# A change to a kernel

A Trainium2 kernel in raw Bass. Each change is traced through the code before it is run; then its result is given, and at the end why.

## The inputs

From the reference program:

~~~python
D_MODEL = 1024
BATCH = 1
SEQ = 256
DEPTH = 1
HEAD_DIM = 64
SCALE = HEAD_DIM ** -0.5
NEG_INF = -1e30
EPS = 1e-6
A_GROUPS = ((128, 1), (512, 4), (2048, 16))
A_HEADS_PER_GROUP = 4
A_HEADS = A_HEADS_PER_GROUP * len(A_GROUPS)
A_WIDTH = A_HEADS * HEAD_DIM
A_OUT = A_HEADS_PER_GROUP * HEAD_DIM
A_BLOCK = max(w // d for w, d in A_GROUPS)
LRU_WIDTH = D_MODEL // 2
LRU_BLOCKS = 8
LRU_BLOCK_DIM = LRU_WIDTH // LRU_BLOCKS
CONV_WIDTH = 4
LRU_C = 8.0
C_HEADS = 8
C_WIDTH = C_HEADS * HEAD_DIM
MOBA_BLOCK = 256
MOBA_TOPK = 3
MOBA_Q_CHUNK = 32
REL_BUCKETS = 32
REL_MAX_DIST = 2048
REL_HEADS = A_HEADS + C_HEADS
FFN_HIDDEN = -(-8 * D_MODEL // (3 * 256)) * 256
IN_SIZES = (A_WIDTH, A_WIDTH, A_WIDTH, LRU_WIDTH, LRU_WIDTH, C_WIDTH, C_WIDTH, C_WIDTH, 3 * D_MODEL)
IN_COLS = sum(IN_SIZES)
DEPTH_2 = 2
ROPE_THETA = 10000.0
Q_BLOCK = 128
A_HEADS_2 = 8
A_KV_HEADS = 2
A_WINDOW = 128
B_HEADS = 4
IDX_HEADS = 4
IDX_DIM = 64
IDX_TOPK_MAX = 256
C_HEADS_2 = 4
C_NOPE = 64
def setup_inputs(seed=0):
    out = dict(first_inputs(seed))
    for name, value in second_inputs(seed + 1).items():
        if name != "x":
            out[name + "_2"] = value
    return out
def setup_inputs(seed=0):
    import zlib
    import numpy as np
    out = dict(_drawn_inputs(seed))
    spreads = {}
    factors = {'lru_ba': 8.0,
     'lru_bx': 6.514,
     'attn_sinks_2': 5.63,
     'c_q_norm_g_2': 4.216,
     'c_kv_norm_g_2': 8.0}
    for name, (base, spread) in spreads.items():
        noise = np.random.default_rng([zlib.crc32(name.encode()), seed]).standard_normal(out[name].shape)
        drawn = base * np.exp(spread * noise) if base else spread * noise
        out[name] = jnp.asarray(drawn.astype(out[name].dtype))
    for name, factor in factors.items():
        out[name] = (out[name] * factor).astype(out[name].dtype)
    return out
~~~

## The kernel

This version passes the check below. Parts that the changes do not touch are left out, as marked.

~~~python
import math
from contextlib import ExitStack
import numpy as np
import concourse.bass as bass
from concourse import mybir
F32 = mybir.dt.float32
F32R = mybir.dt.float32r
ALU = mybir.AluOpType
ACT = mybir.ActivationFunctionType
AX = mybir.AxisListType
P = 128
S = 256
TT = S // P
D = 1024
KD = D // P
NEG = -1e30
SEL = -3e38
HD = 64
# ... lines 19 to 27 left out
SCALE = HD ** -0.5
# ... lines 29 to 39 left out
TW = 2048
COL_TILES = [0, 3, 6, 1, 4, 7, 2, 5, 8] + list(range(9, 31))
N_COL = len(COL_TILES)
G_LATE = 28
T_PA, T_PB, T_PC, T_WO = 31, 32, 34, 36
T_FFN = 40
FFN_E = FFN // 256
T_L = T_FFN + 3 * FFN_E
L_TILES = 66
# ... lines 49 to 73 left out
        for part in range(parts_of(kind, e)):
# ... lines 75 to 85 left out
def moe_tile(l, kind, e, part=0):
# ... lines 87 to 94 left out
    count = 0
# ... lines 96 to 100 left out
    before = [m for m in range(n) if raw_slot(m) == raw_slot(n)]
    return before[-1] + 1 if before else 0
L_COLS = [4, 5, 6, 7, 0, 1, 2, 3]
L_WIDTHS = [min(256, IN2 - tile * 256) for tile in L_COLS]
J_COL = [0, 1, 2, 3, 4, 5, 7, 9]
# ... lines 106 to 119 left out
C_ID, C_MC, C_MA, C_CC, C_SS, C_CC16, C_SS16, C_TRI, C_G8 = 0, 128, 384, 640, 768, 896, 960, 1024, 1040
# ... lines 121 to 161 left out
def rows_of(ap, n=P):
    return bass.AP(ap.tensor, ap.offset, [[0, n]] + [list(x) for x in ap.ap])
class Chain:
    def __init__(self, eng, sem, base=0, per=0, turn=0):
        self.eng, self.sem, self.base, self.per, self.turn, self.n = eng, sem, base, per, turn, 0
    def __call__(self, ins, apart=None):
# ... lines 168 to 175 left out
def build(nc, I, out):
    with ExitStack() as ctx:
# ... lines 178 to 181 left out
        ps = ctx.enter_context(nc.psum_tensor("ps", [P, 8, 512], F32))
# ... lines 183 to 185 left out
        whi = sb("whi", [P, 3, TW], F32R)
        wlo = sb("wlo", [P, 3, TW], F32R)
        act_hi = sb("act_hi", [P, KD, S], F32R)
        act_lo = sb("act_lo", [P, KD, S], F32R)
# ... lines 190 to 195 stand in the diff
        pt = sb("pt", [P, 768])
# ... lines 197 to 202 left out
        def carve(at, *shape):
            n = int(np.prod(shape))
            assert at + n <= arena_w
            v = arena[:, at:at + n]
            if len(shape) == 2:
                return v.rearrange("p (a b) -> p a b", a=shape[0])
            if len(shape) == 3:
                return v.rearrange("p (a b c) -> p a b c", a=shape[0], b=shape[1])
            return v
        R1, R2, R3 = 0, 30 * 256, 50 * 256
# ... lines 213 to 219 left out
        qc = carve(R2 + 2048, 4, S)
        kc = carve(R2 + 3072, 4, S)
        vc = carve(R2 + 4096, TT, C_HEADS * HD)
# ... lines 223 to 229 stand in the diff
        gb = carve(R3 + 1040, LC, S)
# ... lines 231 to 248 left out
        o1 = o0 + 3072
        cn = carve(o1, TT, C_QR + C_KVR)
        q_c = carve(o1 + 768, TT, 384)
        kv_c = carve(o1 + 1536, TT, 512)
        kcat = carve(o1 + 2560, TT, 4, 96)
# ... lines 254 to 259 stand in the diff
        o2 = o1 + 7424
# ... lines 261 to 280 left out
        one_g = carve(m1 + 336, TT, 4)
        gates_t = carve(m1 + 344, TT, N_EXP)
        g4 = carve(m1 + 376, TT, 4)
        key = carve(m1 + 384, 4)
# ... lines 285 to 296 left out
        xt_hi, xt_lo = (x[:, 0:8, :].rearrange("p a b -> p (a b)").rearrange("p (t d) -> p t d", t=TT) for x in (mix_hi, mix_lo))
# ... lines 298 to 303 left out
        f_t = carve(R1 + 512, 512)
# ... lines 305 to 313 left out
        rstd = tiny(2)
# ... lines 315 to 336 left out
        g_col = sb("g_col", [P, 3 * KD])
# ... lines 338 to 343 left out
        hi_made, lo_made, tile_used = sem("hi_made"), sem("lo_made"), sem("tile_used")
        ring_free = sem("ring_free")
# ... lines 346 to 348 left out
        tr_full, tr_hi, tr_lo = sem("tr_full"), sem("tr_hi"), sem("tr_lo")
        var_ready, rstd_ready = sem("var_ready"), sem("rstd_ready")
        x_in, c_in, init_in, prm_in, lru_in, gln_in = ([sem("x_in0"), sem("x_in1")], sem("c_in"), sem("init_in"), sem("prm_in"),
                                                       sem("lru_in"), sem("gln_in"))
        g_in = sem("g_in")
        gmix_in, gmix_full, gmix_col, sq_sum, warm_rows, diag_set = (sem("gmix_in"), sem("gmix_full"), sem("gmix_col"), sem("sq_sum"),
                                                                     sem("warm_rows"), sem("diag_set"))
        k_full, k_hi, k_lo, x_added, gcol2 = sem("k_full"), sem("k_hi"), sem("k_lo"), sem("x_added"), sem("gcol2")
# ... lines 357 to 360 left out
        sc_full, l_ready, p_ready, pt_full, pt_ready, pv_full, o_ready = (
            sem("sc_full"), sem("l_ready"), sem("p_ready"), sem("pt_full"), sem("pt_ready"), sem("pv_full"), sem("o_ready"))
# ... lines 363 to 369 left out
        g_full, u_full, silu_done, t_ready, hid_h, hid_l = (
            sem("g_full"), sem("u_full"), sem("silu_done"), sem("t_ready"), sem("hid_h"), sem("hid_l"))
# ... lines 372 to 377 left out
        rt_full, rt_exp, sc_turned, one_ready, counted, ord_ready, put_ready = (
            sem("rt_full"), sem("rt_exp"), sem("sc_turned"), sem("one_ready"), sem("counted"), sem("ord_ready"), sem("put_ready"))
        xt_h, xt_l, xg_full, xg_h, xg_l = sem("xt_h"), sem("xt_l"), sem("xg_full"), sem("xg_h"), sem("xg_l")
# ... lines 381 to 391 left out
        def apart(eng, semaphore, value):
# ... lines 393 to 395 left out
            with eng.register() as awaited:
# ... lines 397 to 402 stand in the diff
                heads = [g * A_PER + i for g in range(A_GROUPS)]
# ... lines 404 to 462 left out
        def _(sp):
            def load(c, v, n, src):
# ... lines 465 to 473 left out
                sp.dma_start(d, src).then_inc(raw_in[raw_slot(c + 3 * v) if isinstance(v, int) else c % 3], 16)
            w_in = I["w_in"][0].rearrange("(k p) c -> p k c", p=P)
            for t in range(TT):
                sp.dma_start(x_tok[:, t, :], I["x"][0, t * P:(t + 1) * P, :]).then_inc(x_in[t], 16)
            for n, tile in enumerate(COL_TILES):
                load(n, 0, TW, w_in[:, :, tile * 256:(tile + 1) * 256])
            load(T_PA, 0, TW, I["p_a"][0].rearrange("(k p) c -> p k c", p=P))
            for j in range(2):
# ... lines 482 to 489 stand in the diff
            w_dn = I["w_down"][0].rearrange("(a k p) c -> a p k c", k=2, p=P)
# ... lines 491 to 503 left out
            def load_gate_up(n, row, k0, kk):
# ... lines 505 to 507 left out
                for i, w in enumerate(w_gate_up):
                    d = raw_of(n)[:, i * kk * 256:(i + 1) * kk * 256].rearrange("p (k c) -> p k c", k=kk)
                    sp.dma_start(d, w[row][:, k0:k0 + kk, :]).then_inc(raw_in[raw_slot(n)], 16)
            for l in range(LAYERS):
                t0 = T_L + l * L_TILES
                for n, tile in enumerate(L_COLS):
# ... lines 514 to 517 left out
                    if n == 6:
                        load(t0 + J_UKV, 0, 512, I["w_ukv_2"][l])
                for j in range(4):
# ... lines 521 to 526 stand in the diff
                sp.dma_start(ln_g, rows_of(I["ln2_g_2"][l])).then_inc(gln_in, 16)
                sp.dma_start(ln_b, rows_of(I["ln2_b_2"][l])).then_inc(gln_in, 16)
                sp.wait_ge(ord_ready, l + 1)
                first = {}
# ... lines 531 to 535 left out
                def gate_up(e, half):
                    kind = "AB"[half]
                    kk = 4 // parts_of(kind, e)
# ... lines 539 to 543 left out
                        load(moe_tile(l, "D", e, part), 0, 2 * c, w_d[row(e)][:, :, part * c:(part + 1) * c])
# ... lines 545 to 672 left out
        def _(pe):
            link = Chain(pe, pe_seq)
            def tile_ready(c, v=0):
                pe.wait_ge(lo_made, v * 3 + (c + 1))
            def three(o, ah, al, bh, bl, first, last):
                pe.matmul(o, ah, bh, start=first, stop=False)
                pe.matmul(o, ah, bl, start=False, stop=False)
                return pe.matmul(o, al, bh, start=False, stop=last)
            def cols_tile(c, v, bank, n, rows, parts=(0, 1)):
                tile_ready(c, v)
                s = c % 3
                wh = whi[:, s, 0:KD * n].rearrange("p (k c) -> p k c", k=KD)
                wl = wlo[:, s, 0:KD * n].rearrange("p (k c) -> p k c", k=KD)
                for part in parts:
                    m = slice(part * P, (part + 1) * P)
                    for k in range(KD):
                        f, g = k == 0, k == KD - 1
                        if rows:
                            o = ps[:, bank, part * 256:part * 256 + n]
                            last = three(o, act_hi[:, k, m], act_lo[:, k, m], wh[:, k, :], wl[:, k, :], f, g)
                        else:
                            o = ps[:, bank, part * 256:(part + 1) * 256]
                            last = three(o, wh[:, k, m], wl[:, k, m], act_hi[:, k, :], act_lo[:, k, :], f, g)
                if parts[-1] == 1:
                    last.then_inc(tile_used, 1)
            def down_tile(c, v, hi, lo, first, last):
                tile_ready(c, v)
                s = c % 3
                wh = whi[:, s, :].rearrange("p (k c) -> p k c", k=2)
                wl = wlo[:, s, :].rearrange("p (k c) -> p k c", k=2)
                for t in range(TT):
                    for half in range(2):
                        for k in range(2):
                            m, n = slice(t * P, (t + 1) * P), slice(half * 512, half * 512 + 512)
                            o = ps[:, 4 + 2 * t + half, :]
                            f, g = first and k == 0, last and k == 1
                            a, b, cc, d = hi[:, k, m], lo[:, k, m], wh[:, k, n], wl[:, k, n]
                            pe.matmul(o, a, cc, start=f, stop=False)
                            pe.matmul(o, a, d, start=False, stop=False)
                            x = pe.matmul(o, b, cc, start=False, stop=g)
                        if last and not (t and half):
                            x.then_inc(early_out, 1)
                x.then_inc(tile_used, 1)
            def turn(src, t, before):
                for half in range(2):
                    pe.wait_ge(tok_ready, before + 2 * t + half + 1)
                    for i in range(4):
                        k = 4 * half + i
                        x = pe.transpose(ps[:, 2 * t + half, i * P:(i + 1) * P], src[:, t, k * P:(k + 1) * P], ident)
                    x.then_inc(tr_full, 1)
# ... lines 723 to 740 left out
            def keep_warm(bank, n, rows=idle_rows):
                for _ in range(n):
                    pe.matmul(ps[:, bank, :].rearrange("p (a b) -> p a b", a=2), rows[:, 0, 0:P], rows, start=True, stop=True)
# ... lines 744 to 754 left out
            def values(u, n):
                pe.wait_ge(pt_ready, n + 1)
                if not (isinstance(n, int) and n < 2):
                    pe.wait_ge(o_ready, n - 1)
                o, kts = pv_at(u), u["w"] // P
                for i in range(u["n"]):
                    for kt in range(kts):
# ... lines 762 to 764 left out
                        else:
# ... lines 766 to 776 stand in the diff
                    o = ps[:, 4 + k // 2, (k % 2) * S + t * P:(k % 2) * S + (t + 1) * P]
# ... lines 778 to 788 stand in the diff
                wl = wlo[:, c % 3, :].rearrange("p (k c) -> p k c", k=KD)
                m = slice(0, P)
                o = ps[:, 0, 0:256]
                pe.wait_ge(hi_made, c + 1)
                for k in range(KD):
                    if k % 2 == 0:
                        pe.wait_ge(k_hi, pairs + k // 2 + 1)
# ... lines 796 to 804 left out
            for s in range(N_COL):
# ... lines 806 to 851 left out
                if s == 28:
                    pe.wait_ge(o_ready, 14)
                    pe.wait_ge(pt_ready, 14)
                    for q in range(6):
                        src = o_a[:, :, q * P:(q + 1) * P] if q < 2 else o_c[:, :, (q - 2) * P:(q - 1) * P]
                        for t in range(TT):
# ... lines 858 to 877 stand in the diff
            pe.wait_ge(p_read, 1)
            project(T_PC, (0, 1), 4, 6)
            project(T_PC + 1, (2, 3), 4, 6)
            pe.wait_ge(p_read, 3)
            for j in range(4):
# ... lines 883 to 891 stand in the diff
                    if first:
# ... lines 893 to 896 left out
                    if not first:
                        pe.wait_ge(t_ready, e)
# ... lines 899 to 905 stand in the diff
                with pe.Fori(2, count) as e:
                    gate_up(c0 - 1, v0 + e, e)
                    down(c0 + 1, v0 + e, e, False, False)
                down(c0 + 3 * count - 1, v0, count, False, True)
            experts(T_FFN, 0, FFN_E)
# ... lines 911 to 943 stand in the diff
                    x.then_inc(tb_full, 1)
                def tb_wait(b):
                    pe.wait_ge(tb_free, l * 9 + b)
                def pairs(c0, n):
                    return [h[:, t, c0 + i * P:c0 + (i + 1) * P] for i in range(n) for t in range(TT)]
                def doubled(which):
                    return [twice[which][:, t, :] for t in range(TT)]
# ... lines 951 to 957 stand in the diff
                    tile_ready(T_L + J_UQ, v)
                    s = (T_L + J_UQ) % 3
                    wh = whi[:, s, 0:768].rearrange("p (k c) -> p k c", k=2)
                    wl = wlo[:, s, 0:768].rearrange("p (k c) -> p k c", k=2)
# ... lines 962 to 965 left out
                    x.then_inc(tile_used, 1)
                def up_keys():
                    tile_ready(T_L + J_UKV, v)
                    s = (T_L + J_UKV) % 3
                    for t in range(TT):
# ... lines 971 to 977 stand in the diff
                turns(pairs(IQ, 2) + doubled(0))
# ... lines 979 to 1092 left out
                for half in range(2):
                    pe.wait_ge(tr_hi, l * 12 + 7 + half)
                    route(1, half, (0, 1))
                    pe.wait_ge(tr_lo, l * 12 + 7 + half)
                    x = route(1, half, (2,))
                x.then_inc(tile_used, 1)
                pe.wait_ge(rt_exp, l + 1)
                for t in range(TT):
                    x = pe.transpose(ps[:, 5, t * 16:(t + 1) * 16], gt_sb[:, t * P:(t + 1) * P], ident[0:16, 0:16])
                x.then_inc(sc_turned, 1)
# ... lines 1103 to 1116 stand in the diff
                        for q in range(3):
# ... lines 1118 to 1126 left out
                def half_hidden(kind, p):
                    e = MOE_SEQ[p]
                    parts = parts_of(kind, e)
                    kk = 4 // parts
                    xs_hi, xs_lo = (act_hi, act_lo) if wide(e) else (xg_hi, xg_lo)
                    for part in range(parts):
                        n = moe_tile(l, kind, e, part)
                        tile_ready(n)
                        wh = whi[:, n % 3, 0:TW // parts].rearrange("p (two k c) -> p two k c", two=2, k=kk)
                        wl = wlo[:, n % 3, 0:TW // parts].rearrange("p (two k c) -> p two k c", two=2, k=kk)
# ... lines 1137 to 1172 left out
                        n = moe_tile(l, "D", e, part)
# ... lines 1174 to 1198 left out
                    n = moe_tile(l, "D", MOE_SEQ[N_EXP - 1])
# ... lines 1200 to 1236 left out
                tile_ready(moe_tile(l, "D", MOE_SEQ[N_EXP - 1]))
# ... lines 1238 to 1246 left out
        def _(act):
# ... lines 1248 to 1290 left out
            for k in range(KD):
                act.wait_ge(k_full, k // 2 + 1)
                x = act.activation(act_hi[:, k, :], ps[:, 4 + k // 2, (k % 2) * S:(k % 2 + 1) * S], ACT.Copy, scale=g_col[:, k:k + 1])
                if k % 2:
                    x.then_inc(k_hi, 1)
            def sum_squares(nth):
                for t in range(TT):
                    for half in range(2):
# ... lines 1299 to 1309 stand in the diff
            def evac(s):
                act.wait_ge(tile_used, s + 1)
                ct = COL_TILES[s]
                src = ps[:, s % 2, :].rearrange("p (a b) -> p a b", a=2)
                if ct < 3:
                    dst = qa[:, 2 * ct:2 * ct + 2, :]
                elif ct < 6:
                    dst = ka[:, 2 * (ct - 3):2 * (ct - 3) + 2, :]
                elif ct < 9:
                    dst = va[:, :, (ct - 6) * 256:(ct - 5) * 256]
                elif ct < 11:
# ... lines 1321 to 1323 left out
                    dst = xbp[:, 2 * (ct - 9):2 * (ct - 9) + 2, 3:3 + S]
                elif ct < 13:
                    dst = gb[:, 2 * (ct - 11):2 * (ct - 11) + 2, :]
                elif ct < 15:
                    dst = qc[:, 2 * (ct - 13):2 * (ct - 13) + 2, :]
# ... lines 1329 to 1410 left out
            def experts(c0, v0, count):
                def silu(e, c, v):
                    act.wait_ge(tile_used, v * 3 + (c + 1))
# ... lines 1414 to 1424 stand in the diff
                hidden(0, None, 0)
                split_hi(c0 + 4, v0)
# ... lines 1427 to 1429 left out
                def body(e, last):
# ... lines 1431 to 1434 left out
                    if not last:
                        split_hi(c0 + 3, v0 + e)
                with act.Fori(2, count - 1) as e:
# ... lines 1438 to 1444 stand in the diff
                if l == 0:
# ... lines 1446 to 1452 stand in the diff
                act.dma_start(sinks, rows_of(I["attn_sinks_2"][l])).then_inc(lay_in, 16)
                act.dma_start(c_g[:, 0:C_QR], rows_of(I["c_q_norm_g_2"][l])).then_inc(lay_in, 16)
                act.dma_start(c_g[:, C_QR:C_QR + C_KVR], rows_of(I["c_kv_norm_g_2"][l])).then_inc(lay_in, 16)
                act.dma_start(rbias, rows_of(I["router_bias_2"])).then_inc(lay_in, 16)
                def evac_h(n):
                    act.wait_ge(tile_used, l * L_TILES + (T_L + J_COL[n] + 1))
                    c0, src = L_COLS[n] * 256, ps[:, (N_COL + n) % 2, :].rearrange("p (a b) -> p a b", a=2)
                    if c0 < AK:
                        dst = h[:, :, 0:512].rearrange("p t (j b d) -> p t j b d", b=2, d=HD)[:, :, :, c0 // 256, :]
                        src = src.rearrange("p a (j d) -> p a j d", d=HD)
                    else:
                        dst, src = h[:, :, c0:c0 + L_WIDTHS[n]], src[:, :, 0:L_WIDTHS[n]]
# ... lines 1465 to 1558 left out
                def hidden(p):
                    act.wait_ge(m_turned, l * 16 + p + 1)
                    n = 2 if wide(MOE_SEQ[p]) else 1
                    act.activation(hs_hi[:, 0:n, :, :].rearrange("p s c q -> p (s c q)"), ps[:, 2, 0:n * 256], ACT.Copy)\
                        .then_inc(m_hi2, 1)
# ... lines 1564 to 1567 left out
                    act.wait_ge(tile_used, moe_used(l, "D", e))
# ... lines 1569 to 1599 left out
        def _(dve):
            link = Chain(dve, dve_seq)
            def split_lo(c, v=0, n=TW):
                dve.wait_ge(hi_made, v * 3 + (c + 1))
                dve.tensor_tensor(wlo[:, c % 3, 0:n], raw_of(c, v)[:, 0:n], whi[:, c % 3, 0:n].bitcast(F32), ALU.subtract)\
                    .then_inc(lo_made, 1)
# ... lines 1606 to 1618 left out
            def half_of(half):
                return slice(half * 512, half * 512 + 512)
# ... lines 1621 to 1625 left out
                lk(dve.scalar_tensor_tensor(out=p, in0=scores_at(u), scalar=u["scale"], in1=u["bias"], op0=ALU.mult, op1=ALU.add))
# ... lines 1627 to 1636 left out
            def outs(u, n, lk):
# ... lines 1638 to 1645 left out
                r = spread(rden[:, slot, 0:m], 2, HD)
# ... lines 1647 to 1654 stand in the diff
            dve.wait_ge(gmix_full, 1)
            dve.tensor_copy(g_col[:, 0:KD], ps[:, 2, 0:KD]).then_inc(gmix_col, 1)
            dve.wait_ge(c_in, 16)
            for t in range(TT):
                dve.wait_ge(rstd_ready, t + 1)
                dve.tensor_scalar(diag[:, t, :], ident, rstd[:, t:t + 1], None, ALU.mult).then_inc(diag_set, 1)
            split_lo(0)
            dve.wait_ge(gmix_col, 1)
            for k in range(KD):
                dve.wait_ge(k_hi, k // 2 + 1)
# ... lines 1665 to 1774 left out
            def add_and_factor(used, nth):
# ... lines 1776 to 1779 left out
                def mean_square(t):
                    dve.wait_ge(sq_sum, 4 * nth - 2 + 2 * t + 2)
                    link(dve.tensor_tensor(var[:, t:t + 1], squares[:, 2 * t:2 * t + 1], squares[:, 2 * t + 1:2 * t + 2], ALU.add))
                    dve.tensor_scalar(var[:, t:t + 1], var[:, t:t + 1], 1.0 / D, EPS_RMS, ALU.mult, ALU.add).then_inc(var_ready, 1)
                def diagonal(t):
                    dve.wait_ge(rstd_ready, 2 * nth + t + 1)
                    dve.tensor_scalar(diag2[:, t, :], ident, rstd[:, t:t + 1], None, ALU.mult).then_inc(diag_set, 1)
# ... lines 1787 to 1790 left out
                add(1, 1)
# ... lines 1792 to 1801 stand in the diff
                        x.then_inc(k_lo, 1)
# ... lines 1803 to 1805 left out
            def experts(c0, v0, count):
                def product(e, c, v):
                    dve.wait_ge(tile_used, v * 3 + (c + 1))
                    if not (isinstance(e, int) and e == 0):
                        dve.wait_ge(hid_l, e)
                    up = ps[:, 1, :].rearrange("p (a b) -> p a b", a=2)
                    t3 = f_t.rearrange("p (a b) -> p a b", a=2)
# ... lines 1813 to 1822 stand in the diff
                hidden(0)
                split_lo(c0 + 4, v0)
# ... lines 1825 to 1827 left out
                def body(e, last):
# ... lines 1829 to 1832 left out
                    if not last:
                        split_lo(c0 + 3, v0 + e)
                with dve.Fori(2, count - 1) as e:
# ... lines 1836 to 1848 stand in the diff
                def split(j):
                    split_lo(T_L + j, v, L_SIZES.get(j, TW))
                def norm_stats(q, c0, n):
                    for t in range(TT):
# ... lines 1853 to 1860 left out
                        else:
# ... lines 1862 to 1872 stand in the diff
                split(5)
                dve.wait_ge(ring_free, l * 8 + (N_COL + 4))
# ... lines 1875 to 1921 left out
                def mix_turned(half):
                    for t in range(TT):
                        dve.wait_ge(tr_hi, (l * 3) * 4 + (2 * half + t + 1))
                        m = mix_lo[:, 4 * half:4 * half + 4, t * P:(t + 1) * P]
                        dve.tensor_tensor(m, ps[:, MIX_BANK[half][t], :].rearrange("p (k c) -> p k c", k=4),
                                          mix_hi[:, 4 * half:4 * half + 4, t * P:(t + 1) * P].bitcast(F32), ALU.subtract).then_inc(tr_lo, 1)
                nu = l * U_PER + U_L0
                for i in range(U_PER + 3):
# ... lines 1930 to 1935 left out
                    if i == U_PER + 1:
# ... lines 1937 to 1945 stand in the diff
                        dve.scalar_tensor_tensor(out=x_tok[:, t, c], in0=x_tok[:, t, c], scalar=rstd[:, t:t + 1], in1=ln_b[:, c],
                                                 op0=ALU.mult, op1=ALU.add).then_inc(tok_ready, 2 // parts)
# ... lines 1948 to 1953 left out
                for t in range(TT):
# ... lines 1955 to 1968 left out
                    dve.wait_ge(rstd_ready, l * 4 + 7 + t)
# ... lines 1970 to 1978 stand in the diff
                lk(dve.reciprocal(sc, sc))
# ... lines 1980 to 1999 left out
                lk(dve.tensor_tensor(gsum, gsum, cntg, ALU.max))
# ... lines 2001 to 2008 stand in the diff
                                            op0=ALU.mult, op1=ALU.add))
# ... lines 2010 to 2015 stand in the diff
                lk(dve.tensor_reduce(pos, place, AX.X, ALU.add))
# ... lines 2017 to 2048 left out
                def hidden(p):
                    dve.wait_ge(m_hi2, l * 16 + p + 1)
                    n = 2 if wide(MOE_SEQ[p]) else 1
                    w = lambda x: x[:, 0:n, :, :].rearrange("p s c q -> p (s c q)")
                    dve.tensor_tensor(w(hs_lo), ps[:, 2, 0:n * 256], w(hs_hi).bitcast(F32), ALU.subtract).then_inc(m_lo2, 1)
# ... lines 2054 to 2064 left out
                            dve.wait_ge(tile_used, moe_used(l, "D", MOE_SEQ[p]))
# ... lines 2066 to 2096 left out
                def add_out(t, half):
                    if t and half:
                        dve.wait_ge(tile_used, moe_used(l, "D", MOE_SEQ[N_EXP - 1]))
# ... lines 2100 to 2104 left out
                    add_out(0, half)
                spread_of(lk, 0, EPS_LN, False)
# ... lines 2107 to 2124 stand in the diff
        "p_b", "p_c", "w_out", "g_ffn", "w_gu", "w_down", "g_final", "w_in_2", "attn_sinks_2", "c_q_norm_g_2",
        "c_kv_norm_g_2", "w_uq_2", "w_ukv_2", "w_out_2", "ln1_g_2", "ln1_b_2", "w_router_2", "router_bias_2",
# ... lines 2127 to 2142 left out
~~~

## The check

Each version is built for the chip and then run in the instruction-level simulator with its race detector on. The run must end, and the outputs must be finite and agree with the reference within bounds. A version can fail by a data race, a semaphore race, a deadlock, NaN or inf, wrong values, a read of memory that it has not written, or a refusal by the build. The simulator fills memory that was never written with NaN and refuses most reads of bytes that still belong to an earlier tile. The race detector takes semaphore waits and drains, with what follows from them, as order. Queue order serves between TensorE's matmuls and transposes, except in the row-tile case below; on another engine it does not order a compute instruction's write after an earlier compute instruction's read, whatever the distance. It also counts as data races, when nothing orders them, two engines on one PSUM bank and 32-partition quadrant, reads included; two matmuls from different row tiles of one tiling mode into one bank and quadrant; and two Pool instructions in which different Q7 cores both read or both write the same 16 partitions, the cores being counted from each operand's start partition. A wait on an engine's compute instruction covers its earlier compute instructions. Most reads of SBUF or PSUM bytes last written under another tensor's name are refused, padding included.

## Change 1, to the kernel above

~~~diff
--- before.py
+++ after.py
@@ -190,6 +190,7 @@
         mix_hi = sb("mix_hi", [P, 10, S], F32R)
         mix_lo = sb("mix_lo", [P, 10, S], F32R)
         hid_hi, hid_lo = mix_hi[:, 8:10, :], mix_lo[:, 8:10, :]
+        hid2_hi, hid2_lo = mix_hi[:, 0:2, :], mix_lo[:, 0:2, :]
         x_tok = sb("x_tok", [P, TT, D])
         cst = sb("cst", [P, C_ALL])
         pbuf = sb("pbuf", [P, 2, 768])
@@ -223,7 +224,6 @@
         merged = carve(R2, KD, S)
         diag2 = carve(R2 + 2048, TT, P)
         squared = [carve(at, 512) for at in (R2 + 2304, R2 + 2816, R2 + 3328, R1 + 1536)]
-        g_fin = carve(R2 + 4096, D)
         LP = S + 4
         xbp = carve(R3, LC, LP)
         lru_th = gelu_t
@@ -254,6 +254,7 @@
         qc_t = carve(o1 + 3328, 4, S)
         twice = [carve(o1 + 3328, TT, P), carve(o1 + 10240, TT, P)]
         kc_t = carve(o1 + 4352, 4, S)
+        g_fin = carve(o1, D)
         ln_g = carve(o1 + 3328, D)
         ln_b = carve(o1 + 4352, D)
         mix_tok = carve(o1 + 5376, TT, D)
@@ -397,6 +398,10 @@
                 eng.reg_mov(awaited, value)
                 eng.wait_ge(c_in, 16)
                 eng.wait_ge(semaphore, awaited)
+        def turned_at(k, m, apart):
+            if apart and m.start:
+                return ps[:, 6 + k // 4, (k % 4) * P:(k % 4 + 1) * P]
+            return ps[:, 2 + k // 2, (k % 2) * S + m.start:(k % 2) * S + m.stop]
         def unit_first(u):
             if u < 8:
                 i, t = u // 2, 1 - u % 2
@@ -482,8 +487,6 @@
                 load(T_PB + j, 0, TW, I["p_b"][0].rearrange("(k p) c -> p k c", p=P)[:, :, j * 512:(j + 1) * 512])
             for j in range(2):
                 load(T_PC + j, 0, TW, I["p_c"][0].rearrange("(k p) c -> p k c", p=P)[:, :, j * 512:(j + 1) * 512])
-            sp.wait_ge(o_ready, 14)
-            sp.dma_start(g_fin, rows_of(I["g_final"])).then_inc(g_in, 16)
             for j in range(4):
                 load(T_WO + j, 0, TW, I["w_out"][0].rearrange("(a k p) c -> a p k c", k=2, p=P)[j])
             w_gu = I["w_gu"][0].rearrange("(k p) c -> p k c", p=P)
@@ -521,6 +524,8 @@
                     load(t0 + J_WO + j, 0, TW, w_o2[l * 4 + j])
                 load(t0 + J_RT, 0, 128, w_rt)
                 sp.wait_ge(o_ready, l * U_PER + (U_L0 + U_PER))
+                if l == 0:
+                    sp.dma_start(g_fin, rows_of(I["g_final"])).then_inc(g_in, 16)
                 sp.dma_start(ln_g, rows_of(I["ln1_g_2"][l])).then_inc(gln_in, 16)
                 sp.dma_start(ln_b, rows_of(I["ln1_b_2"][l])).then_inc(gln_in, 16)
                 sp.wait_ge(tok_ready, l * 8 + 4)
@@ -766,11 +771,12 @@
                             oo, f, g = o[:, i * HD:(i + 1) * HD], kt == 0, kt == kts - 1
                         x = pe.matmul(oo, pt[:, b * P:(b + 1) * P], u["v"][i][kt], start=f, stop=g)
                 x.then_inc(pv_full, 1)
+            pe.wait_ge(warm_rows, 1)
+            keep_warm(3, 12)
             pe.wait_ge(c_in, 16)
             pe.wait_ge(gmix_in, 16)
             pe.transpose(ps[:, 2, 0:KD], g_rows, ident[0:KD, 0:KD]).then_inc(gmix_full, 1)
-            pe.wait_ge(warm_rows, 1)
-            keep_warm(3, 5)
+            keep_warm(3, 6)
             for t in range(TT):
                 pe.wait_ge(diag_set, t + 1)
                 for k in range(KD):
@@ -778,11 +784,11 @@
                     x = pe.matmul(o, x_tok[:, t, k * P:(k + 1) * P], diag[:, t, :], start=True, stop=True)
                     if t == TT - 1 and k % 2:
                         x.then_inc(k_full, 1)
-            def turn_scaled(t, signal):
+            def turn_scaled(t, apart, signal):
                 for k in range(KD):
-                    o = ps[:, 2 + k // 2, (k % 2) * S + t * P:(k % 2) * S + (t + 1) * P]
+                    o = turned_at(k, slice(t * P, (t + 1) * P), apart)
                     x = pe.matmul(o, x_tok[:, t, k * P:(k + 1) * P], diag2[:, t, :], start=True, stop=True)
-                    if signal and k % 2:
+                    if signal and k % (4 if apart and t else 2) == (3 if apart and t else 1):
                         x.then_inc(k_full, 1)
             def first_tile(c, pairs):
                 wh = whi[:, c % 3, :].rearrange("p (k c) -> p k c", k=KD)
@@ -858,20 +864,23 @@
                             b = 2 * q + t
                             x = pe.transpose(ps[:, (2, 3, 6)[b // 4], (b % 4) * P:(b % 4 + 1) * P], src[:, t, :], ident)
                     x.then_inc(ot_full, 1)
-            def project(c, banks_, kk, k0):
+            def project(c, banks_, kk, k0, last_bank=None):
                 tile_ready(c)
                 w = TW // kk
                 wh = whi[:, c % 3, :].rearrange("p (k c) -> p k c", k=kk)
                 wl = wlo[:, c % 3, :].rearrange("p (k c) -> p k c", k=kk)
-                for ct in range(w // P):
+                order = range(w // P) if last_bank is None else list(range(2, w // P)) + [0, 1]
+                for ct in order:
+                    if last_bank is not None and ct == 0:
+                        pe.wait_ge(ring_free, last_bank)
                     o = ps[:, banks_[ct // 2], (ct % 2) * 256:(ct % 2) * 256 + 256]
                     m = slice(ct * P, (ct + 1) * P)
                     for k in range(kk):
                         x = three(o, wh[:, k, m], wl[:, k, m], mix_hi[:, k0 + k, :], mix_lo[:, k0 + k, :], k == 0, k == kk - 1)
                 x.then_inc(tile_used, 1)
-            pe.wait_ge(ring_free, N_COL)
+            pe.wait_ge(ring_free, N_COL - 1)
             pe.wait_ge(ot_lo, 3)
-            project(T_PA, (0, 1, 2, 3), 2, 0)
+            project(T_PA, (0, 1, 2, 3), 2, 0, N_COL)
             pe.wait_ge(hb_lo, 1)
             project(T_PB, (4, 5), 4, 2)
             project(T_PB + 1, (6, 7), 4, 2)
@@ -883,9 +892,10 @@
                 pe.wait_ge(m_lo, j // 2 + 1)
                 down_tile(T_WO + j, 0, act_hi[:, 2 * j:2 * j + 2, :], act_lo[:, 2 * j:2 * j + 2, :], j == 0, j == 3)
             for t in range(TT):
-                keep_warm(0, (6, 2)[t], mix_hi[:, 0:2, :])
+                if t == 0:
+                    keep_warm(0, 6, mix_hi[:, 0:2, :])
                 pe.wait_ge(diag_set, TT + t + 1)
-                turn_scaled(t, t == 1)
+                turn_scaled(t, False, t == 1)
             def experts(c0, v0, count):
                 def gate_up(c, v, e):
                     first = isinstance(e, int) and e == 0
@@ -899,7 +909,7 @@
                     cols_tile(c + 1, v, 1, 256, False)
                 def down(c, v, e, first, last):
                     pe.wait_ge(hid_l, e)
-                    down_tile(c, v, hid_hi, hid_lo, first, last)
+                    down_tile(c, v, hid2_hi if last else hid_hi, hid2_lo if last else hid_lo, first, last)
                 gate_up(c0, v0, 0)
                 gate_up(c0 - 1, v0 + 1, 1)
                 down(c0 + 1, v0 + 1, 1, True, False)
@@ -911,33 +921,29 @@
             for l in range(LAYERS):
                 v = l * (L_TILES // 3)
                 lk = link
-                for t in range(TT):
-                    if l == 0:
-                        keep_warm(0, (6, 0)[t])
+                if l == 0:
+                    keep_warm(0, 6)
+                    for t in range(TT):
                         pe.wait_ge(diag_set, 2 * TT + t + 1)
-                        if t:
-                            pe.wait_ge(k_lo, 12)
-                        turn_scaled(t, True)
-                        if t == 0:
-                            tile_ready(T_L)
-                            wh, wl = (x[:, T_L % 3, :].rearrange("p (k c) -> p k c", k=KD) for x in (whi, wlo))
-                            for k in range(KD):
-                                pe.wait_ge(k_lo, 8 + k // 2 + 1)
-                                three(ps[:, N_COL % 2, 0:256], act_hi[:, k, 0:P], act_lo[:, k, 0:P], wh[:, k, :], wl[:, k, :],
+                        turn_scaled(t, True, True)
+                    tile_ready(T_L)
+                    wh, wl = (x[:, T_L % 3, :].rearrange("p (k c) -> p k c", k=KD) for x in (whi, wlo))
+                    for t in range(TT):
+                        m = slice(t * P, (t + 1) * P)
+                        for k in range(KD):
+                            pe.wait_ge(k_lo, 8 + 4 * t + k // 2 + 1)
+                            x = three(ps[:, N_COL % 2, t * 256:(t + 1) * 256], act_hi[:, k, m], act_lo[:, k, m], wh[:, k, :], wl[:, k, :],
                                       k == 0, k == KD - 1)
-                        continue
-                    if t == 0:
-                        keep_warm(2, 20)
-                    turn(x_tok, t, l * 8 - 4)
-                    if t == 0:
-                        keep_warm(4, 8)
-                        pe.wait_ge(tr_lo, l * 12 - 2)
-                        cols_tile(T_L, v, N_COL % 2, L_WIDTHS[0], True, (0,))
-                cols_tile(T_L + 1, v, (N_COL + 1) % 2, L_WIDTHS[1], True, (0,))
-                if l == 0:
-                    pe.wait_ge(k_lo, 16)
+                    x.then_inc(tile_used, 1)
                 else:
+                    keep_warm(2, 4)
+                    turn(x_tok, 0, l * 8 - 4)
+                    keep_warm(4, 6)
+                    pe.wait_ge(tr_lo, l * 12 - 2)
+                    cols_tile(T_L, v, N_COL % 2, L_WIDTHS[0], True, (0,))
+                    turn(x_tok, 1, l * 8 - 4)
                     pe.wait_ge(tr_lo, l * 12)
+                    cols_tile(T_L, v, N_COL % 2, L_WIDTHS[0], True, (1,))
                 def turns(items, b0=2, k=P):
                     for b, src in enumerate(items):
                         x = pe.transpose(banks(b0, b0 + 2)[0:k, b * P:(b + 1) * P], src, ident)
@@ -951,7 +957,7 @@
                 def columns(n, parts=(0, 1)):
                     if n >= 2:
                         pe.wait_ge(ring_free, l * 8 + (N_COL + n - 1))
-                    cols_tile(T_L + J_COL[n], v, (N_COL + n) % 2, L_WIDTHS[n], True, (1,) if n < 2 else parts)
+                    cols_tile(T_L + J_COL[n], v, (N_COL + n) % 2, L_WIDTHS[n], True, parts)
                 def up_queries():
                     pe.wait_ge(idx_relu, l + 1)
                     pe.wait_ge(cn_lo, l + 1)
@@ -971,7 +977,7 @@
                         m = slice(t * P, (t + 1) * P)
                         x = three(ps[:, 6 + t, :], mix_hi[:, 2, m], mix_lo[:, 2, m], whi[:, s, 0:512], wlo[:, s, 0:512], True, True)
                     x.then_inc(tile_used, 1)
-                for n in range(3):
+                for n in range(1, 3):
                     columns(n)
                 columns(3, (0,))
                 pe.wait_ge(rope_done, l * 5 + 1)
@@ -1103,14 +1109,14 @@
                 keep_warm(7, 12)
                 pe.wait_ge(one_ready, l + 1)
                 ones, upper = cst[:, C_ONE:C_ONE + P], cst[:, C_UP:C_UP + P]
+                pe.matmul(ps[:, 5, 32:36], ones, one_g[:, 0, :], start=True, stop=False)
+                pe.matmul(ps[:, 5, 32:36], ones, one_g[:, 1, :], start=False, stop=True).then_inc(counted, 1)
                 pe.matmul(ps[:, 6, 0:8], upper, one_g.rearrange("p t g -> p (t g)"), start=True, stop=False)
-                pe.matmul(ps[:, 6, 4:8], ones, one_g[:, 0, :], start=False, stop=True)
-                pe.matmul(ps[:, 6, 8:12], ones, one_g[:, 0, :], start=True, stop=False)
-                pe.matmul(ps[:, 6, 8:12], ones, one_g[:, 1, :], start=False, stop=True).then_inc(counted, 1)
+                pe.matmul(ps[:, 6, 4:8], ones, one_g[:, 0, :], start=False, stop=True).then_inc(counted, 1)
                 xk_hi, xk_lo = (x.rearrange("p t (k d) -> p t k d", k=KD) for x in (xt_hi, xt_lo))
                 keep_warm(7, 10)
                 pe.wait_ge(put_ready, l + 1)
-                pe.wait_ge(xt_l, l * 2 + 2)
+                pe.wait_ge(xt_l, l * 3 + 3)
                 for k in range(KD):
                     if k == KD - 1:
                         pe.wait_ge(g4_l, l + 1)
@@ -1299,11 +1305,10 @@
                         act.wait_ge(x_added, 4 * nth - 4 + 2 * t + half + 1)
                         act.activation(squared[2 * t + half], x_tok[:, t, half * 512:half * 512 + 512], ACT.Square,
                                        accum_out=squares[:, 2 * t + half:2 * t + half + 1]).then_inc(sq_sum, 1)
-            def scaled_hi(g0, pairs, m):
+            def scaled_hi(g0, pairs, m, apart=False):
                 for k in range(KD):
-                    act.wait_ge(k_full, pairs + k // 2 + 1)
-                    x = act.activation(act_hi[:, k, m], ps[:, 2 + k // 2, (k % 2) * S + m.start:(k % 2) * S + m.stop], ACT.Copy,
-                                       scale=g_col[:, g0 + k:g0 + k + 1])
+                    act.wait_ge(k_full, pairs + k // (4 if apart and m.start else 2) + 1)
+                    x = act.activation(act_hi[:, k, m], turned_at(k, m, apart), ACT.Copy, scale=g_col[:, g0 + k:g0 + k + 1])
                     if k % 2:
                         x.then_inc(k_hi, 1)
             split_hi(1)
@@ -1414,11 +1419,11 @@
                     if not (isinstance(e, int) and e == 0):
                         act.wait_ge(t_ready, e)
                     act.activation(f_silu, ps[:, 0, :], ACT.Silu).then_inc(silu_done, 1)
-                def hidden(e, c, v):
+                def hidden(e, c, v, dst=hid_hi):
                     act.wait_ge(t_ready, e + 1)
                     if c is not None:
                         act.wait_ge(tile_used, v * 3 + (c + 1))
-                    act.activation(hid_hi, f_t.rearrange("p (a b) -> p a b", a=2), ACT.Copy).then_inc(hid_h, 1)
+                    act.activation(dst, f_t.rearrange("p (a b) -> p a b", a=2), ACT.Copy).then_inc(hid_h, 1)
                 silu(0, c0, v0)
                 split_hi(c0 + 2, v0)
                 split_hi(c0 + 3, v0)
@@ -1438,7 +1443,7 @@
                     body(e, False)
                 body(count - 1, True)
                 split_hi(T_L)
-                hidden(count - 1, c0 - 2, v0 + count)
+                hidden(count - 1, None, 0, hid2_hi)
             experts(T_FFN, 0, FFN_E)
             for l in range(LAYERS):
                 v = l * (L_TILES // 3)
@@ -1446,7 +1451,7 @@
                     split_hi(T_L + 1)
                     sum_squares(2)
                     for t in range(TT):
-                        scaled_hi(2 * KD, 8 + 4 * t, slice(t * P, (t + 1) * P))
+                        scaled_hi(2 * KD, 8 + 4 * t, slice(t * P, (t + 1) * P), True)
                 else:
                     turned_hi(l * 3 - 1, act_hi)
                     act.wait_ge(tok_ready, l * 8)
@@ -1647,8 +1652,8 @@
                 if u["one_bank"]:
                     src, r = (x.rearrange("p (b j) e -> p b j e", b=2) for x in (src, r))
                 dve.tensor_tensor(o, src, r, ALU.mult).then_inc(o_ready, 1)
-            dve.wait_ge(x_in[0], 16)
-            dve.tensor_copy(mix_hi[:, 8:10, :].rearrange("p a b -> p (a b)"), x_tok[:, 0, 0:512]).then_inc(warm_rows, 1)
+            link(dve.memset(pt[:, 0:512], 1.0))
+            dve.tensor_copy(mix_hi[:, 8:10, :].rearrange("p a b -> p (a b)"), pt[:, 0:512]).then_inc(warm_rows, 1)
             for t in range(TT):
                 dve.wait_ge(sq_sum, t + 1)
                 dve.tensor_scalar(var[:, t:t + 1], squares[:, t:t + 1], 1.0 / D, EPS_RMS, ALU.mult, ALU.add).then_inc(var_ready, 1)
@@ -1792,10 +1797,10 @@
                 diagonal(0)
                 mean_square(1)
                 return diagonal
-            def scaled_lo(g0, pairs, m):
+            def scaled_lo(g0, pairs, m, apart=False):
                 for k in range(KD):
-                    dve.wait_ge(k_hi, pairs + k // 2 + 1)
-                    x = dve.scalar_tensor_tensor(out=act_lo[:, k, m], in0=ps[:, 2 + k // 2, (k % 2) * S + m.start:(k % 2) * S + m.stop],
+                    dve.wait_ge(k_hi, pairs + (k // 4 * 2 + 2 if apart and m.start else k // 2 + 1))
+                    x = dve.scalar_tensor_tensor(out=act_lo[:, k, m], in0=turned_at(k, m, apart),
                                                  scalar=g_col[:, g0 + k:g0 + k + 1], in1=act_hi[:, k, m].bitcast(F32),
                                                  op0=ALU.mult, op1=ALU.subtract)
                     if k % 2:
@@ -1813,10 +1818,9 @@
                     s3 = f_silu.rearrange("p (a b) -> p a b", a=2)
                     dve.wait_ge(silu_done, e + 1)
                     dve.tensor_tensor(t3, up, s3, ALU.mult).then_inc(t_ready, 1)
-                def hidden(e):
+                def hidden(e, hi=hid_hi, lo=hid_lo):
                     dve.wait_ge(hid_h, e + 1)
-                    dve.tensor_tensor(hid_lo, f_t.rearrange("p (a b) -> p a b", a=2), hid_hi.bitcast(F32),
-                                      ALU.subtract).then_inc(hid_l, 1)
+                    dve.tensor_tensor(lo, f_t.rearrange("p (a b) -> p a b", a=2), hi.bitcast(F32), ALU.subtract).then_inc(hid_l, 1)
                 split_lo(c0 + 2, v0)
                 product(0, c0 + 1, v0)
                 split_lo(c0 + 3, v0)
@@ -1836,13 +1840,13 @@
                     body(e, False)
                 body(count - 1, True)
                 split_lo(T_L)
-                hidden(count - 1)
+                hidden(count - 1, hid2_hi, hid2_lo)
             experts(T_FFN, 0, FFN_E)
             split_lo(T_L + 1)
             diagonal = add_and_factor(T_L, 2)
-            scaled_lo(2 * KD, 8, slice(0, P))
             diagonal(1)
-            scaled_lo(2 * KD, 12, slice(P, S))
+            scaled_lo(2 * KD, 8, slice(0, P), True)
+            scaled_lo(2 * KD, 12, slice(P, S), True)
             def layer(l, last):
                 v = l * (L_TILES // 3)
                 lk = link
@@ -1862,11 +1866,6 @@
                             ins.then_inc(cn_var, 1)
                 split(2)
                 split(3)
-                if l == 0:
-                    dve.wait_ge(g_in, 16)
-                    for t in range(TT):
-                        dve.scalar_tensor_tensor(out=x_tok[:, t, :], in0=x_tok[:, t, :], scalar=rstd[:, t:t + 1], in1=g_fin,
-                                                 op0=ALU.mult, op1=ALU.mult)
                 split(4)
                 dve.wait_ge(ring_free, l * 8 + (N_COL + 3))
                 norm_stats(0, CQ, C_QR)
@@ -1937,9 +1936,14 @@
                         split(11)
                 split(12)
                 mix_turned(1)
+                if l == 0:
+                    dve.wait_ge(g_in, 16)
+                    for t in range(TT):
+                        lk(dve.scalar_tensor_tensor(out=x_tok[:, t, :], in0=x_tok[:, t, :], scalar=rstd[:, t:t + 1], in1=g_fin,
+                                                    op0=ALU.mult, op1=ALU.mult))
                 split(13)
-                def layer_norm(t, parts=2):
-                    for part in range(parts):
+                def layer_norm(t, parts=2, only=None):
+                    for part in range(parts) if only is None else only:
                         c = slice(part * D // parts, (part + 1) * D // parts)
                         lk(dve.scalar_tensor_tensor(out=x_tok[:, t, c], in0=x_tok[:, t, c], scalar=mv[:, t, 0:1], in1=ln_g[:, c],
                                                     op0=ALU.subtract, op1=ALU.mult))
@@ -1970,9 +1974,10 @@
                     layer_norm(t, 1 + t)
                 for half in range(2):
                     turned_lo_half(l * 3 + 1, 1, half)
-                for t in range(TT):
+                def rest_of(t, c):
                     dve.wait_ge(xt_h, l * 2 + t + 1)
-                    dve.tensor_tensor(xt_lo[:, t, :], x_tok[:, t, :], xt_hi[:, t, :].bitcast(F32), ALU.subtract).then_inc(xt_l, 1)
+                    dve.tensor_tensor(xt_lo[:, t, c], x_tok[:, t, c], xt_hi[:, t, c].bitcast(F32), ALU.subtract).then_inc(xt_l, 1)
+                rest_of(0, slice(0, D))
                 dve.wait_ge(sc_turned, l + 1)
                 sc, bi, _ = rt
                 lk(dve.tensor_scalar(sc, ps[:, 5, 0:32].rearrange("p (t e) -> p t e", t=TT), 1.0, None, ALU.add))
@@ -2001,8 +2006,9 @@
                 beaten(gsum, 2)
                 ranks(2, cntg)
                 dve.tensor_scalar(flat(one_g), cntg, 0.5, None, ALU.is_lt).then_inc(one_ready, 1)
-                dve.wait_ge(counted, l + 1)
-                lk(dve.scalar_tensor_tensor(out=key, in0=ps[:, 6, 8:12], scalar=4.0, in1=cst[:, C_G8:C_G8 + 4],
+                rest_of(1, half_of(0))
+                dve.wait_ge(counted, l * 2 + 1)
+                lk(dve.scalar_tensor_tensor(out=key, in0=ps[:, 5, 32:36], scalar=4.0, in1=cst[:, C_G8:C_G8 + 4],
                                             op0=ALU.mult, op1=ALU.add))
                 lk(dve.tensor_reduce(kmax, key, AX.X, ALU.max))
                 lk(dve.scalar_tensor_tensor(out=vec8, in0=cst[:, C_SGN:C_SGN + 8], scalar=kmax, in1=cst[:, C_G8:C_G8 + 8],
@@ -2010,6 +2016,8 @@
                 dve.tensor_scalar(vec8, vec8, 3, None, ALU.bitwise_and).then_inc(ord_ready, 1)
                 dve.wait_ge(ord_ready, l + 1)
                 lk(dve.scalar_tensor_tensor(out=at_g, in0=vec8[:, 0:4], scalar=1.0, in1=vec8[:, 0:4], op0=ALU.min, op1=ALU.add))
+                rest_of(1, half_of(1))
+                dve.wait_ge(counted, l * 2 + 2)
                 lk(dve.scalar_tensor_tensor(out=place, in0=spread(at_g, 1, TT), scalar=float(P),
                                             in1=ps[:, 6, 0:8].rearrange("p (t g) -> p t g", t=TT), op0=ALU.mult, op1=ALU.add))
                 lk(dve.tensor_tensor(place, place, one_g, ALU.mult))
@@ -2107,18 +2115,20 @@
                 add_out(1, 0)
                 dve.wait_ge(gln_in, l * 64 + 64)
                 dve.wait_ge(rstd_ready, l * 4 + 9)
-                layer_norm(0)
+                layer_norm(0, only=(0,) if last else (0, 1))
                 add_out(1, 1)
                 spread_of(lk, 1, EPS_LN, False)
-                if not last:
+                if last:
+                    layer_norm(0, only=(1,))
+                else:
                     for half in range(2):
                         turned_lo_half(l * 3 + 2, 0, half)
-                    split_lo(T_L + 1, v + L_TILES // 3)
                 dve.wait_ge(rstd_ready, l * 4 + 10)
                 layer_norm(1)
                 if not last:
                     for half in range(2):
                         turned_lo_half(l * 3 + 2, 1, half)
+                    split_lo(T_L + 1, v + L_TILES // 3)
             for l in range(LAYERS):
                 layer(l, l == LAYERS - 1)
 _INS = ["x", "rel_bias", "g_mix", "w_in", "conv_w", "conv_b", "lru_wa", "lru_ba", "lru_wx", "lru_bx", "lru_lam", "p_a",
~~~

### Trace

1. Hunks in order.
 - `hid2_hi/lo` alias `mix_hi/lo[:, 0:2]`.
 - `g_fin` moves from `R2 + 4096` to `o1`.
 - `turned_at` is new and uses banks 6 and 7 for t=1 when `apart` is set.
 - SP loses `wait_ge(o_ready, 14)`, and the `g_fin` DMA moves into layer 0.
 - The first warm-up moves earlier, fed by a memset of `pt`.
 - `turn_scaled` changes its `k_full` signals.
 - `project` gets a column order and a later `ring_free` wait.
 - The last `down` uses `hid2`.
 - The layer start turns both halves first and finishes tile `T_L` before the next; `columns` starts at 1.
 - `counted` becomes two increments, the counts moving to bank 5.
 - `xt_l` becomes three increments per layer.
 - ACT and DVE take matching changes in `scaled_hi`, `scaled_lo` and `hidden`.
 - The `g_fin` scaling moves late; `layer_norm` gets `only`; a `split_lo(T_L + 1, ...)` moves.

2. Last hidden. ACT `hidden(count - 1, None, 0, hid2_hi)` drops its `tile_used` wait. Could PE still read the target? The outstanding `down` reads `hid_hi`, slices 8:10, while the new target is slices 0:2. Earlier readers of 0:2 are `project(T_PA)` and `keep_warm(0, 6, mix_hi[:, 0:2, :])`. Both precede the gate tiles on PE, and `t_ready` follows a DVE wait on those tiles' `tile_used`. `mix_lo[:, 0:2]` is written by DVE after `hid_h`, on the same chain. PE reads `hid2` after `hid_l >= count`, and only the final call has `last` True. `f_t` is still ordered by `t_ready` and `hid_l`. The dropped wait guarded only the old buffer.

3. First warm-up. `link(dve.memset(pt[:, 0:512], 1.0))` is followed by the copy into `mix_hi[:, 8:10]`, which increments `warm_rows`. The link is the DVE chain used for dependent steps; its body is left out. PE waits `warm_rows` before `keep_warm(3, 12)`. Later writes to `pt` follow PE instructions, which come after that wait. DVE loses its `x_in[0]` wait: does anything read `x_tok` early? DVE's next step waits `sq_sum`, which ACT makes from `x_tok`; PE reads `x_tok` after `diag_set`, which depends on `rstd_ready`. Order holds transitively. Bank 3 is separate from bank 2 and from the targets 4 to 7.

4. `project(T_PA, (0,1,2,3), 2, 0, N_COL)`: w = 1024, eight ct, order 2..7, 0, 1. Tile s uses bank s % 2, so tile 30 is in bank 0 and tile 29 in bank 1. `ring_free >= 30` frees bank 1 for ct 2 and 3, and `ot_lo >= 3` frees banks 2 and 3. Before ct 0, PE waits `ring_free >= 31`, which frees bank 0. The increment lines are left out, but the layer's own `N_COL + n - 1` wait uses the same one-per-tile meaning. `tile_used` rides on the last matmul issued, ct 1, and TensorE completes matmuls in program order as the Trainium skill's TensorE page states.

5. Second scaled turn. `k_full` starts at 8. For t=0, k = 1, 3, 5, 7 signal 9..12; for t=1, k = 3 and 7 signal 13, 14. ACT waits `8 + k//2 + 1`, giving 9..12, then `12 + k//4 + 1`, giving 13 and 14. ACT raises `k_hi` to 12, then 16. DVE for t=1 waits 14 for k 0..3 and 16 for k 4..7, so ACT has left bank 6 or bank 7 when DVE enters it. For t=0 each bank holds one pair and DVE waits for that pair.

6. Are banks 4 to 7 free for those turns? They held the FFN output. `diag_set` is raised by `diagonal(...)`, which comes after `add(1, 1)` on DVE, so a wait on it covers the adds. `diagonal(1)` waits `rstd_ready >= 6`; moving it ahead of `scaled_lo` needs ACT to make the sums of squares behind that rstd before `scaled_hi`, and ACT calls `sum_squares(2)` first. The lines making rstd are left out; the first norm already needs both diagonals before any signal, since only t=1 signals there.

7. `T_L` in layer 0: both t go to bank 31 % 2 = 1, columns t*256, with waits `k_lo >= 9..12` and 13..16. The second group's start clears bits after the first group is complete, so no sum is lost. `tile_used` rises once. `columns(1)` uses bank 0 without a ring wait: the last silu read it before `hid_l >= count`. `columns(2)` waits `ring_free >= 32`, the evacuation of `T_L`. For l=1, `turn(x_tok, 0)` uses banks 0 and 1, `tr_lo >= 10` precedes part 0, `turn(x_tok, 1)` uses banks 2 and 3, and `tr_lo >= 12` precedes part 1, which increments `tile_used`.

8. Moved `split_lo(T_L + 1, next)`: can it deadlock? DVE first needs `tr_hi` of t=1, which needs `turn(x_tok, 1)`. PE reaches that after part 0 of `T_L`, needing only `T_L`'s lo half and t=0's `tr_lo`. PE needs `T_L + 1` only later. No cycle appears.

9. `g_fin` at `o1` spans 1024 words: `cn` (768) and 256 of `q_c`. SP writes after `o_ready` of every unit in layer 0, behind the transposes and rope that read those. DVE waits `g_in >= 16` after `split(12)`: the SP queue ahead includes the router tile, whose three-slot predecessor has been split by then, and `o_ready` was raised by DVE earlier. No cycle. Scaling precedes the output additions. Is `rstd` still the norm's? Printed waits put the next `rstd_ready` at 7, the later layer norm; the latent norm signals through `cn_var`, and its buffer is left out. The removed SP wait guarded the old address alone in the printed lines.

10. Router. Counts go to bank 5 columns 32:36 after `one_ready`, which follows DVE's read of `ps[:, 5, 0:32]`. The first `counted` rides the pair's end, so DVE waits `2l + 1`; bank 6 columns 0:8 start, 4:8 accumulate, and DVE reads after `2l + 2`. DVE on bank 5 and PE on bank 6 are separate banks. `xt_l` gains 1 + 2 per layer, and PE waits `3l + 3`. `rest_of(1, ...)` waits `xt_h`, which the old code required earlier still.

11. Final norm: for `last`, t=0's second half follows `spread_of` of t=1, using `mv[:, 0]` and `rstd[:, 0]`; rstd for t=1 is another column. `tok_ready` totals and order are unchanged.

12. Forecast: no fault was found. The riskiest access is DVE's read of banks 6 and 7 beside ACT, closed by `k // 4 * 2 + 2` in `scaled_lo`; the late use of `rstd` and `g_fin` keeps slight doubt through unprinted lines.

Verdict before the run: it passes the check (chance of passing: 86 in 100).

### Result

The version passed the check. It also gave the right result on a Trainium2 chip.

## Why change 1 passed

A near version failed with a data race:

~~~text
PsumBankConflict: PSUM bank conflict (core 0): DVE READ(ps) and the earlier Activation READ(ps) both use PSUM bank 6, partitions 0-31, and nothing orders them: the earlier instruction is Activation instruction #228 and engine DVE is only synchronized with Activation instructions through #226.
Prior Instruction I-8443 : ACT Activation wait:S[k_full]>=13 out=[dt.float32r@act_hi_set+896:[[2048, 128], [1, 128]]] in=[dt.float32@ps_set+3456:[[4096, 128], [1, 128]], 0, dt.float32@g_col_set+19:[[24, 128], [1, 1]], 0] func=ActivationFunctionType.Copy  update:S[k_hi]++1
[cut]
~~~

From that version to this one:

~~~diff
--- before.py
+++ after.py
@@ -1800,5 +1800,5 @@
             def scaled_lo(g0, pairs, m, apart=False):
                 for k in range(KD):
-                    dve.wait_ge(k_hi, pairs + k // 2 + 1)
+                    dve.wait_ge(k_hi, pairs + (k // 4 * 2 + 2 if apart and m.start else k // 2 + 1))
                     x = dve.scalar_tensor_tensor(out=act_lo[:, k, m], in0=turned_at(k, m, apart),
                                                  scalar=g_col[:, g0 + k:g0 + k + 1], in1=act_hi[:, k, m].bitcast(F32),
~~~

The riskiest access is DVE's read in `scaled_lo` for t=1. `turned_at` now puts four blocks of k in one bank: k 0..3 in bank 6, k 4..7 in bank 7. ACT raises `k_hi` every second k, to 13 after k=1 and 14 after k=3. With `pairs` 12, the line `pairs + (k // 4 * 2 + 2 if apart and m.start else k // 2 + 1)` makes DVE wait 14 for k 0..3 and 16 for k 4..7, so ACT has left a bank before DVE enters it. For t=0 a bank holds one pair, and 9..12 suffice.

The near version waited `pairs + k // 2 + 1`: 13 at k=0, while ACT still had k=2 and k=3 to read. Its message fits. The input `ps_set+3456` is 6*512 + 384, which is k=3 in bank 6; `g_col_set+19` is 16 + 3; DVE is synchronized only through #226, which is k=1 if ACT's copies are consecutive, against #228. Different columns and two reads do not help. The message states that rule, and the Trainium skill's PSUM page agrees: ScalarE-read with VectorE-read on one bank and quadrant raised the collision on 20/20 executes. The near version on a chip: not run.

The trace in hindsight. Step 5 decided it: waits 14 for k 0..3 and 16 for k 4..7, each a whole bank. One phrase of step 1 is too broad: "turns both halves first" holds for `l == 0` only, and step 7 gives the order for l=1, where part 0 of `T_L` comes between the two turns. Recounted: `k_full` 9..12 then 13 and 14; `rstd_ready` 6; `ring_free` 30, 31 and 32; `tr_lo` 10 and 12. Left-out lines carried part of steps 3 (the body of `link`), 4 (the `ring_free` increments), 6 (where rstd is made) and 9 (the readers of `cn` and `q_c`, the latent norm's buffer). The pass, in the simulator and on a chip, settles the doubt of step 9 on `rstd` and `g_fin` for this input.

To carry over. When a change packs more blocks into one PSUM bank on the same 32-partition quadrants, recount the semaphore value at which one engine has left the whole bank on those quadrants before another engine enters it, reads included; a wait per block is then too early.
